# A change to a kernel

A Trainium2 kernel in raw Bass. Each change is traced through the code before it is run; then its result is given, and at the end why.

## The inputs

From the reference program:

~~~python
D_MODEL = 1024
BATCH = 1
SEQ = 256
DEPTH = 1
POOL_WINDOWS = (2, 4, 8, 16)
POOL_GROUPS = len(POOL_WINDOWS)
POOL_GROUP_W = 128
POOL_W = POOL_GROUPS * POOL_GROUP_W
GDN_HEADS = 8
GDN_DK = 128
GDN_DV = 128
GDN_W = GDN_HEADS * GDN_DK
GDN_CONV = 4
GDN_CHUNK = 64
N_BRANCH = 2
IN_SPLITS = (POOL_W,
             POOL_W + 3 * GDN_W,
             POOL_W + 4 * GDN_W,
             POOL_W + 4 * GDN_W + GDN_HEADS,
             POOL_W + 4 * GDN_W + 2 * GDN_HEADS)
IN_W = POOL_W + 4 * GDN_W + 2 * GDN_HEADS + N_BRANCH * D_MODEL
N_EXPERTS = 32
TOP_K = 4
EXPERT_HIDDEN = D_MODEL
SWIGLU_LIMIT = 7.0
SWIGLU_ALPHA = 1.702
MOE_BLOCK = 128
RMS_EPS = 1e-6
ADA_INIT_SCALE = 0.5
kernel_name = "hybrid_pool_gdn_moe_adaln"
_drawn_inputs = setup_inputs
def setup_inputs(seed: int = 0) -> dict:
    key = jax.random.key(seed)
    ks = jax.random.split(key, 26)
    L, D = DEPTH, D_MODEL
    nrm = lambda k, shape: jax.random.normal(k, shape, jnp.float32)
    fan = lambda k, shape, fan_in: nrm(k, shape) * fan_in ** -0.5
    dt = jnp.exp(jax.random.uniform(ks[11], (L, GDN_HEADS), jnp.float32,
                                    minval=math.log(1e-3), maxval=math.log(1e-1)))
    return {
        "x": nrm(ks[0], (BATCH, SEQ, D)),
        "c": nrm(ks[1], (BATCH, D)),
        "ada_w": fan(ks[2], (L, D, 6 * D), D) * ADA_INIT_SCALE,
        "ada_b": 0.01 * nrm(ks[3], (L, 6 * D)),
        "norm_mix_g": 1.0 + 0.05 * nrm(ks[4], (L, D)),
        "norm_ffn_g": 1.0 + 0.05 * nrm(ks[5], (L, D)),
        "w_in": fan(ks[6], (L, D, IN_W), D),
        "conv_w": fan(ks[7], (L, GDN_CONV, 3 * GDN_W), GDN_CONV),
        "pool_w": fan(ks[8], (L, POOL_GROUPS, POOL_GROUP_W, POOL_GROUP_W), POOL_GROUP_W),
        "pool_scale": 1.0 + 0.05 * nrm(ks[9], (L, POOL_W)),
        "a_log": jnp.log(jax.random.uniform(ks[10], (L, GDN_HEADS), jnp.float32, minval=1.0, maxval=16.0)),
        "dt_bias": dt + jnp.log(-jnp.expm1(-dt)),
        "gdn_norm_g": 1.0 + 0.05 * nrm(ks[12], (L, GDN_DV)),
        "w_pool_out": fan(ks[13], (L, POOL_W, D), POOL_W),
        "w_gdn_out": fan(ks[14], (L, GDN_W, D), GDN_W),
        "w_out": fan(ks[15], (L, D, D), D),
        "router_w": fan(ks[16], (L, D, N_EXPERTS), D),
        "router_b": 0.01 * nrm(ks[17], (L, N_EXPERTS)),
        "exp_w1": fan(ks[18], (L, N_EXPERTS, D, 2 * EXPERT_HIDDEN), D),
        "exp_b1": 0.01 * nrm(ks[19], (L, N_EXPERTS, 2 * EXPERT_HIDDEN)),
        "exp_w2": fan(ks[20], (L, N_EXPERTS, EXPERT_HIDDEN, D), EXPERT_HIDDEN),
        "exp_b2": 0.01 * nrm(ks[21], (L, N_EXPERTS, D)),
        "final_norm_g": 1.0 + 0.05 * nrm(ks[22], (D,)),
    }
def setup_inputs(seed=0):
    import zlib
    import numpy as np
    out = dict(_drawn_inputs(seed))
    spreads = {}
    factors = {'ada_b': 3.364,
     'norm_mix_g': 3.447,
     'pool_scale': 5.152,
     'a_log': 3.572,
     'gdn_norm_g': 7.455,
     'router_b': 49.232,
     'exp_b1': 64.0,
     'exp_b2': 64.0,
     'norm_ffn_g': 8.0}
    for name, (base, spread) in spreads.items():
        noise = np.random.default_rng([zlib.crc32(name.encode()), seed]).standard_normal(out[name].shape)
        drawn = base * np.exp(spread * noise) if base else spread * noise
        out[name] = __import__('jax').numpy.asarray(drawn.astype(out[name].dtype))
    for name, factor in factors.items():
        out[name] = (out[name] * factor).astype(out[name].dtype)
    return out
~~~

## The kernel

This version passes the check below. Parts that the changes do not touch are left out, as marked.

~~~python
from contextlib import ExitStack
import numpy as np
import concourse.bass as bass
from concourse import mybir
F32 = mybir.dt.float32
I32 = mybir.dt.int32
U32 = mybir.dt.uint32
ALU = mybir.AluOpType
ACT = mybir.ActivationFunctionType
AX = mybir.AxisListType
P = 128
D = 1024
# ... lines 13 to 25 left out
E = 32
TOPK = 4
SLOTS = 64
MAX_BLOCKS = E + TOPK * S // SLOTS
RING = 6
# ... lines 31 to 39 left out
ROW_C = 0
# ... lines 41 to 85 left out
def program(nc, x, c, ada_w, ada_b, norm_mix_g, norm_ffn_g, w_in, conv_w, pool_w, pool_scale, a_log,
            dt_bias, gdn_norm_g, w_pool_out, w_gdn_out, w_out, router_w, router_b, exp_w1, exp_b1,
            exp_w2, exp_b2, final_norm_g, const, out):
    with ExitStack() as ctx:
        ctx.enter_context(nc.allow_non_contiguous_dma(reason="small parameter rows"))
        def sb(name, shape, dt=F32):
            return ctx.enter_context(nc.sbuf_tensor(name, shape, dt))
        def sem(name):
            return ctx.enter_context(nc.semaphore(name))
        ring = sb("ring", [P, RING, KC, CW])
# ... lines 96 to 137 left out
        rows = work[:, 8832:8960]
# ... lines 139 to 171 left out
        b8 = region_z[:, 2:, :].rearrange("p c s -> p (c s)")
        sel = take(T * SLOTS).rearrange("p (t s) -> p t s", t=T)
        wsel = take(T * P).rearrange("p (t a s) -> p t a s", t=T, a=2)
        wselT = take(T * P)
        onehot = take(SLOTS)
        x_nat = take(512)
        xT = take(512).rearrange("p (c a s) -> p c a s", c=4, a=2)
        act_nat = take(512).rearrange("p (b n) -> p b n", b=2)
        actT = take(512).rearrange("p (b c a s) -> p b c a s", b=2, c=2, a=2)
        glu = take(512).rearrange("p (b n) -> p b n", b=2)
        lin = take(512).rearrange("p (b n) -> p b n", b=2)
        sig = take(512).rearrange("p (b n) -> p b n", b=2)
        y_nat = take(512)
        gt2_row = take(512)
        b2_rows = take(512)
        b1_rows = take(1024)
        fin_g = take(D)
        fin = q_of.rearrange("p h s -> p (h s)").rearrange("p (t d) -> p t d", t=T)
        fin_sq = xn2
        gatew_twice = region_z[:, 0, :].rearrange("p (t n) -> p t n", t=T)
        gatewT = b8[:, 1024:1280]
        blocks_row = b8[0:E, 768:896]
        upto = b8[:, 896:928]
        ends = b8[:, 928:960]
        block_cols = b8[:, 960:964]
        counts_e = b8[0:E, 964:966]
        logits = b8[:, 0:64].rearrange("p (t e) -> p t e", t=T)
        idx = b8[:, 96:112].rearrange("p (t n) -> p t n", t=T)
        mask = b8[:, 192:256].rearrange("p (t e) -> p t e", t=T)
        gatew = b8[:, 256:320].rearrange("p (t e) -> p t e", t=T)
        slot_of = b8[:, 320:384].rearrange("p (t e) -> p t e", t=T)
        each4 = b8[:, 1280:1536].rearrange("p (t r e) -> p t r e", t=T, r=TOPK)
        expw = b8[:, 452:468].rearrange("p (t n) -> p t n", t=T)
        bank = [ctx.enter_context(nc.psum_tensor(f"bank{i}", [P, 512], F32)) for i in range(8)]
        def pair(i):
            return bank[i][:, :].rearrange("p (a s) -> p a s", a=2)
        def turned(f):
            return pair((1, 2, 6, 7)[f // 2])[:, f % 2, :]
        def quad(i):
# ... lines 211 to 227 stand in the diff
        act_adarow = sem("act_adarow")
        pe_adacol = sem("pe_adacol")
        pe_rows = sem("pe_rows")
        vec_cols = sem("vec_cols")
        vec_eps = sem("vec_eps")
        act_c = sem("act_c")
        act_xsq = sem("act_xsq")
        vec_xn = sem("vec_xn")
        pe_xT = sem("pe_xT")
        vec_adastep = sem("vec_adastep")
        vec_ada = sem("vec_ada")
        pe_ada = sem("pe_ada")
        vec_hT = sem("vec_hT")
        pe_pair = sem("pe_pair")
        vec_pair = sem("vec_pair")
        act_pair = sem("act_pair")
        vec_conv = sem("vec_conv")
        act_silu = sem("act_silu")
        pe_bastrips = sem("pe_bastrips")
        act_bastrips = sem("act_bastrips")
        pe_ba = sem("pe_ba")
        vec_ba = sem("vec_ba")
        act_ba = sem("act_ba")
        vec_pooled = sem("vec_pooled")
        pe_ypool = sem("pe_ypool")
        vec_ypool = sem("vec_ypool")
        pool_sq = sem("pool_sq")
        pe_ssq = sem("pe_ssq")
        act_norm = sem("act_norm")
        vec_rnorm = sem("vec_rnorm")
        pe_norm = sem("pe_norm")
        vec_norm = sem("vec_norm")
        vec_g = sem("vec_g")
        vec_beg = sem("vec_beg")
        pe_g = sem("pe_g")
        vec_diag = sem("vec_diag")
        pe_grow = sem("pe_grow")
        pe_kk = sem("pe_kk")
        vec_darg = sem("vec_darg")
# ... lines 267 to 331 left out
        pe_hu = sem("pe_hu")
# ... lines 333 to 356 left out
        def slot_as(i, c):
            return ring[:, i, :, :].rearrange("p c n -> p (c n)").rearrange("p (c n) -> p c n", c=c)
        chunks = []
        for half in range(2):
            ada = [("ada", cut(ada_w, CW * (half + 2 * i))) for i in range(2)]
            chunks += ada if half else ada + [("qkv", cut(w_in, COL_QKV + CW * i)) for i in range(2)]
        for i in range(4):
            chunks += [("ada2", cut(ada_w, CW * (4 + i))), ("qkv", cut(w_in, COL_QKV + CW * (2 + i)))]
        chunks += [("ada2", cut(ada_w, CW * (8 + i))) for i in range(3)]
        chunks += [("pool", cut(w_in, COL_POOL)), ("ada2", cut(ada_w, CW * 11))]
        chunks += [("gate0", cut(w_in, COL_GATE + CW * i)) for i in range(2)]
        chunks += [("pool_out", w_pool_out[0].rearrange("(c p) n -> p c n", p=P))]
        chunks += [("z", cut(w_in, COL_Z + CW * i)) for i in range(2)]
        chunks += [("gate1", cut(w_in, COL_GATE + D + CW * i)) for i in range(2)]
        chunks += [("gdn_out", cut(w_gdn_out, CW * i)) for i in range(2)]
        chunks += [("w_out", cut(w_out, CW * i)) for i in range(2)]
        parts_of = {"pool_out": 4}
        chunk_no = {}
        for n, (kind, _) in enumerate(chunks):
            chunk_no.setdefault(kind, []).append(n)
        USES = len(chunks) // RING
        assert len(chunks) % RING == 0
        w1_dram = exp_w1.rearrange("l e (p c) n -> (l e) p c n", p=P)
        w2_dram = exp_w2.rearrange("l e (b h p c) n -> (l e) b p h (c n)", b=2, h=2, p=P)
        def w_slot(n, j, k):
            return ring[:, n % RING, k, j * P:(j + 1) * P]
        block = ctx.enter_context(nc.Block())
        def further_blocks(eng, body):
            eng.wait_ge(vec_route, 1)
            last = eng.value_load(blocks_i[0:1, 2 * P + E:2 * P + E + 1], min_val=E - 2, max_val=MAX_BLOCKS - 2) + 1
            with eng.Fori(1, last) as n:
                body(n)
            return last
        def at_least(eng, sem_, value):
            if not isinstance(value, int) or value > 0:
                eng.wait_ge(sem_, value)
        def expert_of(eng, n):
            return eng.value_load(blocks_i[0:1, bass.ds(n, 1)], min_val=0, max_val=E - 1)
        def first_block_of(eng, e):
            return eng.value_load(blocks_i[0:1, bass.ds(e + (2 * P - 1), 1)], min_val=1, max_val=MAX_BLOCKS - 1)
        def start_of(eng, n):
# ... lines 398 to 404 stand in the diff
            for n, (kind, src) in enumerate(chunks):
                if n >= RING:
                    sp.wait_ge(used[n % RING], n // RING)
                dst = ring[:, n % RING, :, :]
                if kind in parts_of:
                    dst = slot_as(n % RING, parts_of[kind])
                if n in chunk_no["qkv"][:2]:
                    sp.dma_start(dst[:, 0:4, :], src[:, 0:4, :]).then_inc(upper_in[n - 2], 16)
                else:
                    sp.dma_start(dst, src).then_inc(landed[n % RING], 16)
                if n == RING - 1:
                    for m in chunk_no["qkv"][:2]:
                        sp.dma_start(ring[:, m, 4:8, :], chunks[m][1][:, 4:8, :]).then_inc(landed[m], 16)
                if n == RING - 1:
                    sp.dma_start(consts[:, 2 * P + 1:CONST_W], const[:, 2 * P + 1:CONST_W]).then_inc(tables_in, 16)
# ... lines 420 to 438 stand in the diff
            stream(E - 1, first_block_of(sp, E - 1))
            for i in range(2 * T):
                cut_ = slice((i % 2) * 512, (i % 2 + 1) * 512)
                sp.wait_ge(vec_out, i + 1)
                sp.dma_start(out[0, (i // 2) * P:(i // 2 + 1) * P, cut_], fin[:, i // 2, cut_]).then_inc(out_done, 16)
            sp.wait_ge(out_done, 16 * 2 * T)
        @block.gpsimd
        def _(pool):
            pool.wait_ge(vec_hT, 1)
            pool.dma_start(pw, pool_w[0].rearrange("g p n -> p g n")).then_inc(early_in, 16)
            for i in range(2):
                pool.dma_start(wba[:, :, 16 * i:16 * i + 16], cut(w_in, COL_BA, 2 * HEADS)).then_inc(early_in, 16)
            pool.dma_start(small[:, 0:8], dt_bias[0].partition_broadcast(P)).then_inc(early_in, 16)
            pool.dma_start(small[:, 8:16], a_log[0].partition_broadcast(P)).then_inc(early_in, 16)
            pool.dma_start(rb[:, :], router_b[0].partition_broadcast(P)).then_inc(early_in, 16)
            pool.dma_start(rw[:, :, :], router_w[0].rearrange("(c p) n -> p c n", p=P)).then_inc(early_in, 16)
            for i in range(8):
                pool.wait_ge(act_silu, i + 1)
                src = qkv[:, 2 * i:2 * i + 2, :].rearrange("p a s -> p (a s)")
                nc.gpsimd.tensor_tensor(sq[:, i, :], src, src, ALU.mult).then_inc(pool_sq, 1)
            for g in range(2):
                for t in range(T):
                    pool.wait_ge(vec_l, 2 * g + t + 1)
                    nc.gpsimd.tensor_tensor(inv[:, t], decay[:, t], over_heads(const_tile("octs")),
                                            ALU.mult).then_inc(pool_off, 1)
                for t in range(T):
                    pool.wait_ge(act_decay, 4 * g + 2 + t + 1)
                    nc.gpsimd.tensor_tensor(decayT[:, t], decayT[:, t], over_heads(const_tile("causal")),
                                            ALU.mult).then_inc(pool_decay, 1)
                for i, s in enumerate(LEVELS):
                    for t in (range(T) if i else (1, 0)):
                        if i:
                            pool.wait_ge(pe_prod, 8 * g + 2 * (i - 1) + t + 1)
                        else:
                            pool.wait_ge(act_lT, 2 * g + 2 - t)
                        nc.gpsimd.tensor_tensor(off[:, t], lT[:, t], over_heads(const_tile(f"off{s}T")),
                                                ALU.mult).then_inc(pool_off, 1)
            pool.wait_ge(vec_w, 2)
            for b in range(4):
# ... lines 478 to 483 left out
        def _(act):
            act.dma_start(rows[ROW_ADA_B:ROW_ADA_B + 48, :],
# ... lines 486 to 489 left out
            for row, src, n in ((ROW_G1, norm_mix_g, 8), (ROW_G2, norm_ffn_g, 8), (ROW_POOL, pool_scale, 4),
                                (ROW_GDN, gdn_norm_g, 1)):
                act.dma_start(rows[row:row + n, :], src.rearrange("l (r n) -> (l r) n", n=P)).then_inc(rows_in, 16)
# ... lines 493 to 502 left out
            for i, n in enumerate(chunk_no["ada"]):
                act.wait_ge(used[n], 1)
# ... lines 505 to 643 left out
            def serve(n, last=False):
# ... lines 645 to 648 left out
                if not last:
# ... lines 650 to 653 left out
                if not last:
# ... lines 655 to 659 left out
            serve(further_blocks(act, serve), last=True)
# ... lines 661 to 665 left out
                                     accum_out=stat[:, 0, i:i + 1]).then_inc(act_fin, 1)
            for t in range(T):
                fin_square(2 * t)
                fin_square(2 * t + 1)
                act.wait_ge(act_fin, 2 * t + 2)
                act.wait_ge(vec_rms, t + 1)
                nc.scalar.activation(small[:, 20 + t:21 + t], stat[:, 0, 2 * t + 1:2 * t + 2], ACT.Sqrt, scale=1.0 / D,
                                     bias=small[:, 18 + t:19 + t]).then_inc(act_rms, 1)
        @block.tensor
        def _(pe):
            def arrived(n):
                pe.wait_ge(landed[n % RING], 16 * (n // RING + 1))
            done_chunk = []
            def free_slot(n):
                done_chunk.append(n)
            def carry(mm):
                if done_chunk:
                    mm.then_inc(used[done_chunk.pop() % RING], 1)
            def project(out_ap, n, j, rhs, kc=KC, w=None):
                for k in range(kc):
                    mm = nc.tensor.matmul(out_ap, w(k) if w else w_slot(n, j, k), rhs[:, k, :],
                                          start=(k == 0), stop=(k == kc - 1))
                    if k == 0:
                        carry(mm)
                return mm
            def ada_rows(i):
                n = chunk_no["ada"][i]
                arrived(n)
                at_least(pe, act_adarow, i)
                for k in range(KC):
                    j = k % 4
                    mm = nc.tensor.matmul(bank[5][32 * j:32 * j + 32, :], c_act[:, k:k + 1].to_broadcast([P, 32]),
                                          ring[:, n, k, :], start=(k < 4), stop=(k >= 4))
                mm.then_inc(used[n], 1)
            def ada_turned(i):
                pe.wait_ge(act_adarow, i + 1)
                if i == 2:
                    pe.wait_ge(vec_hT, 1)
                for f in range(4):
                    mm = nc.tensor.matmul(bank[4][:, 4 * i + f:4 * i + f + 1], ada_row[i % 2][:, f * P:(f + 1) * P],
# ... lines 706 to 713 stand in the diff
                    nc.tensor.matmul(bank[b][:, 0:P], ident, ident, start=True, stop=True)
            def turn_x_half(half):
                for f in range(4 * half, 4 * half + 4):
                    for t in range(T):
                        mm = nc.tensor.transpose(turned(f)[:, t * P:(t + 1) * P], xt[:, t, f * P:(f + 1) * P], ident)
                mm.then_inc(pe_xT, 1)
            keep_warm(16, 3)
            pe.wait_ge(act_c, 1)
            ada_rows(0)
            pe.wait_ge(vec_xn, 2)
            turn_x_half(0)
            pe.wait_ge(rows_in, 16 * 9)
            nc.tensor.transpose(bank[0][:, 0:ROWS], rows[0:ROWS, :], ident[0:ROWS, 0:ROWS])
            nc.tensor.transpose(bank[0][:, 128:128 + 96], conv_rows[0:96, :], ident[0:96, 0:96]).then_inc(pe_rows, 1)
            ada_turned(0)
            ada_rows(1)
            keep_warm(3, 3)
            ada_turned(1)
            keep_warm(4, 3)
            def ada_columns(n, out_ap):
                pe.wait_ge(vec_ada, n + 1)
                slot = chunk_no["ada2"][n] % RING
                for j in range(4):
                    mm = nc.tensor.matmul(out_ap[:, j:j + 1], ada_sum[:, n % 2, 0, j * P:(j + 1) * P],
                                          ones[:, 0:1], start=True, stop=True)
                    if j == 0:
                        mm.then_inc(used[slot], 1)
                mm.then_inc(pe_ada, 1)
            released = {}
            for i in range(12):
                released[i] = (vec_conv, i + 1)
            for i in range(2):
                released[12 + i] = (vec_pair, i + 1)
            for i in range(4):
                released[14 + i] = (act_pair, i + 1)
            def pair_of(i, n, j, rhs, kc=KC, w=None):
                if i >= 4:
                    pe.wait_ge(*released[i - 4])
                for a in range(2):
# ... lines 753 to 843 left out
            wp = slot_as(n % RING, 4)
# ... lines 845 to 1068 left out
            def mix_out(n, lo=0, hi=KC):
                t, h = n // 2, n % 2
                for k in range(lo, hi):
                    mm = nc.tensor.matmul(bank[4 + n][:, :], region_y[:, k, t * P:(t + 1) * P],
                                          ring[:, chunk_no["w_out"][h] % RING, k, :],
# ... lines 1074 to 1124 left out
            for t in range(T):
                mm = nc.tensor.matmul(bank[5][:, t * E:(t + 1) * E], const_tile("before"), mask[:, t, :],
                                      start=True, stop=(t == 0))
                if t:
                    mm = nc.tensor.matmul(bank[5][:, t * E:(t + 1) * E], ones, mask[:, 0, :], start=False, stop=True)
            mm.then_inc(pe_route, 1)
            pe.wait_ge(act_gt2, 1)
            for t in range(T):
                mm = nc.tensor.matmul(bank[6][0:E, 0:1], mask[:, t, :], ones[:, 0:1], start=(t == 0), stop=(t == 1))
            mm.then_inc(pe_route, 1)
            def gather(m):
                pe.wait_ge(vec_sel, m + 1)
                at_least(pe, act_xT, m)
                for t in range(T):
                    for h in range(2):
                        mm = nc.tensor.matmul(bank[3][h * SLOTS:(h + 1) * SLOTS, :], sel[:, t, :],
                                              h2[:, t, h * 512:(h + 1) * 512], start=(t == 0), stop=(t == T - 1))
                mm.then_inc(pe_gather, 1)
            def turn_x(m):
                pe.wait_ge(act_xnat, m + 1)
                for c in range(4):
                    mm = nc.tensor.transpose(bank[3][:, c * P:(c + 1) * P], x_nat[:, c * P:(c + 1) * P], ident)
                mm.then_inc(pe_xturn, 1)
            def turn_act(n, b):
                pe.wait_ge(vec_act, 2 * n + b + 1)
                for c in range(2):
                    mm = nc.tensor.transpose(bank[b][:, c * P:(c + 1) * P], act_nat[:, b, c * P:(c + 1) * P], ident)
                mm.then_inc(pe_actT, 1)
            def bias(n):
                pe.wait_ge(act_xT, n + 1)
                pe.wait_ge(vec_onehot, n + 1)
                for h in range(2):
                    for b in range(2):
                        nc.tensor.matmul(bank[b][h * SLOTS:(h + 1) * SLOTS, :], onehot[b * SLOTS:b * SLOTS + E, :],
                                         b1_rows[b * SLOTS:b * SLOTS + E, h * 512:(h + 1) * 512],
                                         start=True, stop=False)
            def hidden(n, q, i, b):
                c = 2 * q + i
                for h in range(2):
                    lo = b * D + h * 512
# ... lines 1165 to 1203 stand in the diff
                for t in range(T):
                    for h in range(2):
                        at = slice(h * SLOTS, (h + 1) * SLOTS)
                        mm = nc.tensor.matmul(bank[4 + 2 * t + h][:, :], wselT[at, t * P:(t + 1) * P], y_nat[at, :],
                                              start=False, stop=last, skip_group_check=True)
                    if last:
                        mm.then_inc(pe_moe, 1)
            def biases_out():
                pe.wait_ge(vec_route, 1)
                pe.wait_ge(vec_b2, 2)
                for t in range(T):
                    for h in range(2):
                        at = slice(h * SLOTS, h * SLOTS + E)
                        nc.tensor.matmul(bank[4 + 2 * t + h][:, :], gatewT[at, t * P:(t + 1) * P], b2_rows[at, :],
                                         start=True, stop=False, skip_group_check=True)
            def turn_sel(n):
                pe.wait_ge(vec_wsel, n + 1)
                for t in range(T):
                    mm = nc.tensor.transpose(bank[2][:, t * P:(t + 1) * P],
                                             wsel[:, t].rearrange("p a s -> p (a s)"), ident)
                mm.then_inc(pe_selT, 1)
            def finish_block(n, e=0):
                turn_sel(n)
                turn_act(n, 0)
                turn_x(n + 1)
                turn_act(n, 1)
                pe.wait_ge(act_selT, n + 1)
                w2_chunk(n, 0, e)
                w2_chunk(n, 1, e)
            def serve(n):
                e = expert_of(pe, n)
                bias(n)
                for q in range(4):
                    w1_chunk(n, q, e)
                gather(n + 1)
                combine(n - 1)
                finish_block(n, e)
            def serve_last(n):
                e = E - 1
                bias(n)
                w1_chunk(n, 0, e)
                w1_chunk(n, 1, e)
# ... lines 1246 to 1259 stand in the diff
            pe.wait_ge(vec_blocks, 1)
            nc.tensor.matmul(bank[6][:, 32:32 + E], blocks_row, const_tile("causal")[0:E, 0:E],
# ... lines 1262 to 1268 stand in the diff
            for i in range(2):
                mm = nc.tensor.transpose(bank[6][0:1, 64 + i * P:64 + (i + 1) * P], block_cols[:, i:i + 1], ident)
            mm.then_inc(pe_route, 1)
            w1_chunk(0, 1)
            pe.wait_ge(vec_gatew, 1)
            for t in range(T):
                mm = nc.tensor.transpose(bank[2][:, t * P:(t + 1) * P], gatew_twice[:, t, :], ident)
            mm.then_inc(pe_route, 1)
            w1_chunk(0, 2)
            w1_chunk(0, 3)
            gather(1)
            biases_out()
            finish_block(0)
            n_last = further_blocks(pe, serve)
            serve_last(n_last)
            combine(n_last, last=True)
        @block.vector
        def _(dve):
            chain = [0]
            def link(*steps):
                for ins in steps:
                    chain[0] += 1
                    ins.then_inc(vec_chain, 1)
                dve.wait_ge(vec_chain, chain[0])
            tt, ts, stt = nc.vector.tensor_tensor, nc.vector.tensor_scalar, nc.vector.scalar_tensor_tensor
            copy, recip = nc.vector.tensor_copy, nc.vector.reciprocal
            nc.vector.memset(small[:, 16:17], EPS).then_inc(vec_eps, 1)
            dve.wait_ge(act_xsq, 3)
            link(recip(stat[:, 0, 2:4], stat[:, 0, 2:4]))
            for t in range(T):
                ts(xt[:, t, :], xt[:, t, :], stat[:, 0, 2 + t:3 + t], None, ALU.mult).then_inc(vec_xn, 1)
            dve.wait_ge(pe_rows, 1)
            copy(cols[:, :], bank[0][:, 0:ROWS]).then_inc(vec_cols, 1)
            copy(conv_cols[:, :, :], bank[0][:, 128:128 + 96].rearrange("p (j b) -> p j b", j=TAPS)).then_inc(vec_cols, 1)
            dve.wait_ge(vec_cols, 2)
            def ada_sums(n, place):
                dve.wait_ge(landed[place % RING], 16 * (place // RING + 1))
                if n > 1:
                    dve.wait_ge(pe_ada, n - 1)
                w = ring[:, place % RING, :, :]
# ... lines 1309 to 1331 left out
            for i in range(12):
                dve.wait_ge(pe_pair, i + 1)
                src = pair(i % 4)
                for j in range(TAPS - 1, -1, -1):
                    shift = TAPS - 1 - j
                    steps = []
                    for a in range(2):
                        f = 2 * i + a
                        w = conv_cols[:, j, f:f + 1]
                        if shift == 0:
                            steps.append(ts(qkv[:, f, :], src[:, a, :], w, None, ALU.mult))
                        else:
                            steps.append(stt(qkv[:, f, shift:S], src[:, a, 0:S - shift], w, qkv[:, f, shift:S],
# ... lines 1345 to 1363 left out
            src, held = u_pool, (pool_a, pool_b)
            for i in range(4):
                dst, w = held[i % 2], 2 ** i
                link(tt(dst[:, i:4, w:S], src[:, i:4, w:S], src[:, i:4, 0:S - w], ALU.add),
                     copy(dst[:, i:4, 0:w], src[:, i:4, 0:w]))
                src = dst
# ... lines 1370 to 1372 left out
            for i, w in enumerate(WINDOWS):
                src = held[i % 2]
                link(tt(pool_b[:, i, 0:16], src[:, i, 0:16], counts[:, i, :], ALU.mult),
                     stt(pool_b[:, i, 16:S], src[:, i, 16:S], 1.0 / w, u_pool[:, i, 16:S], ALU.mult, ALU.subtract))
# ... lines 1377 to 1428 left out
            for g in range(2):
# ... lines 1430 to 1488 left out
                for i, s in enumerate(LEVELS):
                    for t in range(T):
# ... lines 1491 to 1494 left out
                        elif 2 * s == HALF:
# ... lines 1496 to 1581 left out
                             slot_of[:, t, bass.ds(e, 1)], None, ALU.is_equal)
                ins.then_inc(vec_sel, 1)
            def mark(e):
                ts(onehot, ones[:, 0:SLOTS], const_tile("expert")[:, bass.ds(e, 1)], None, ALU.mult)\
                    .then_inc(vec_onehot, 1)
            dve.wait_ge(pe_route, 1)
            dve.wait_ge(vec_mask, 2)
            link(stt(slot_of, bank[5][:, 0:2 * E].rearrange("p (t e) -> p t e", t=T), 1.0, mask, ALU.add, ALU.mult))
            select(0, 0)
            mark(0)
            dve.wait_ge(pe_route, 2)
            link(ts(counts_e[:, 0:1], bank[6][0:E, 0:1], float(SLOTS), 1.0, ALU.is_gt, ALU.add))
            for k in range(2, -(-S // SLOTS)):
                link(ts(counts_e[:, 1:2], bank[6][0:E, 0:1], float(SLOTS * k), None, ALU.is_gt))
                link(tt(counts_e[:, 0:1], counts_e[:, 0:1], counts_e[:, 1:2], ALU.add))
            ts(blocks_row, ones[0:E, :], counts_e[:, 0:1], None, ALU.mult).then_inc(vec_blocks, 1)
            dve.wait_ge(pe_route, 3)
            row = const_tile("row")
            link(ts(upto, bank[6][:, 32:32 + E], row, None, ALU.is_le))
            link(tt(ends, bank[6][:, 32:32 + E], upto, ALU.mult))
            link(nc.vector.tensor_reduce(block_cols[:, 0:1], upto, AX.X, ALU.add),
                 nc.vector.tensor_reduce(block_cols[:, 2:3], ends, AX.X, ALU.max))
            link(ts(block_cols[:, 0:1], block_cols[:, 0:1], float(E - 1), None, ALU.min),
                 tt(block_cols[:, 1:2], row, block_cols[:, 2:3], ALU.subtract))
            ts(block_cols[:, 1:2], block_cols[:, 1:2], float(SLOTS), float(S - SLOTS), ALU.mult, ALU.min)\
                .then_inc(vec_blocks, 1)
            dve.wait_ge(act_top, 1)
            link(nc.vector.tensor_reduce(expw[:, :, 4:5], expw[:, :, 0:4], AX.X, ALU.add))
            link(recip(expw[:, :, 4:5], expw[:, :, 4:5]))
            link(tt(expw[:, :, 0:4], expw[:, :, 0:4], expw[:, :, 4:5].to_broadcast([P, T, 4]), ALU.mult))
            link(*(tt(each4[:, t], each4[:, t], expw[:, t, 0:TOPK].unsqueeze(2).to_broadcast([P, TOPK, E]), ALU.mult)
                   for t in range(T)))
            link(*(nc.vector.tensor_reduce(gatew[:, t, :], each4[:, t].rearrange("p r e -> p e r"), AX.X, ALU.add)
                   for t in range(T)))
            dve.wait_ge(vec_gatew0, 1)
            copy(gatew_twice[:, :, 0:E], gatew)
            copy(gatew_twice[:, :, SLOTS:SLOTS + E], gatew).then_inc(vec_gatew, 1)
            dve.wait_ge(pe_route, 4)
            link(ts(small[0:1, 24:25], bank[6][0:1, 32 + E - 1:32 + E], -2.0, None, ALU.add))
            copy(blocks_i[:, 2 * P + E:2 * P + E + 1], small[0:1, 24:25])
# ... lines 1622 to 1628 stand in the diff
            ins.then_inc(vec_b2, 1)
            dve.wait_ge(pe_route, 5)
            copy(gatewT, bank[2][:, 0:S]).then_inc(vec_b2, 1)
            def gated(n, b):
                at_least(dve, vec_act, 2 * n + b - 1)
                src = bank[b][:, :].rearrange("p (i a) -> p a i", a=2)
                ts(glu[:, b, :], src[:, 0, :], LIMIT, None, ALU.min).then_inc(vec_glu, 1)
                ts(lin[:, b, :], src[:, 1, :], LIMIT, -LIMIT, ALU.min, ALU.max).then_inc(vec_lin, 1)
                dve.wait_ge(vec_lin, 4 * n + 2 * b + 1)
                stt(lin[:, b, :], lin[:, b, :], 1.0, glu[:, b, :], ALU.add, ALU.mult).then_inc(vec_lin, 1)
                dve.wait_ge(vec_lin, 4 * n + 2 * b + 2)
                dve.wait_ge(act_sig, 2 * n + b + 1)
                at_least(dve, pe_actT, 2 * n + b - 1)
                tt(act_nat[:, b, :].rearrange("q (c p) -> q p c", c=2), lin[:, b, :].rearrange("q (p c) -> q p c", c=2),
                   sig[:, b, :].rearrange("q (p c) -> q p c", c=2), ALU.mult).then_inc(vec_act, 1)
            def serve(n, last=False):
                e, start = (0, 0) if isinstance(n, int) else (expert_of(dve, n), start_of(dve, n))
                if not last:
                    e_next, start_next = expert_of(dve, n + 1), start_of(dve, n + 1)
                at_least(dve, pe_selT, n)
                for t in range(T):
                    ins = ts(wsel[:, t], slots[:, bass.ds(start, SLOTS)].unsqueeze(1).to_broadcast([P, 2, SLOTS]),
                             slot_of[:, t, bass.ds(e, 1)], gatew[:, t, bass.ds(e, 1)], ALU.is_equal, ALU.mult)
                ins.then_inc(vec_wsel, 1)
                dve.wait_ge(pe_gather, n + 1)
                if not last:
# ... lines 1655 to 1666 stand in the diff
            serve(further_blocks(dve, serve), last=True)
            def add_experts(t, half):
                cut_ = slice(half * 512, (half + 1) * 512)
                dve.wait_ge(pe_moe, t + 1)
                tt(fin[:, t, cut_], bank[4 + 2 * t + half][:, :], xt[:, t, cut_], ALU.add).then_inc(vec_fin, 1)
            def half_of_squares(t):
                dve.wait_ge(act_fin, 2 * t + 1)
                ts(small[:, 18 + t:19 + t], stat[:, 0, 2 * t:2 * t + 1], 1.0 / D, EPS, ALU.mult, ALU.add)\
                    .then_inc(vec_rms, 1)
            def scale_out(t):
                dve.wait_ge(act_rms, t + 1)
                link(recip(small[:, 22 + t:23 + t], small[:, 20 + t:21 + t]))
                for half in range(2):
                    cut_ = slice(half * 512, (half + 1) * 512)
                    stt(fin[:, t, cut_], fin[:, t, cut_], small[:, 22 + t:23 + t], fin_g[:, cut_],
                        ALU.mult, ALU.mult).then_inc(vec_out, 1)
            add_experts(0, 0)
            add_experts(0, 1)
            half_of_squares(0)
# ... lines 1686 to 1692 stand in the diff
        "dt_bias", "gdn_norm_g", "w_pool_out", "w_gdn_out", "w_out", "router_w", "router_b", "exp_w1", "exp_b1",
        "exp_w2", "exp_b2", "final_norm_g"]
_OUT = (1, S, D)
def kernel(**inputs):
    import numpy as _np
    import concourse.bacc as _bacc
    from concourse import mybir as _mybir
    from concourse.bass_utils import run_bass_kernel_spmd as _run
    nc = _bacc.Bacc("TRN2", target_bir_lowering=False, num_devices=1)
    arrays, args = {}, []
    for name in _INS:
        a = _np.ascontiguousarray(inputs[name])
        arrays[f"in_{name}_dram"] = a
        args.append(nc.dram_tensor(f"in_{name}_dram", a.shape, _mybir.dt.from_np(a.dtype), kind="ExternalInput").ap())
    arrays["in_const_dram"] = constants()
    args.append(nc.dram_tensor("in_const_dram", (P, CONST_W), _mybir.dt.float32, kind="ExternalInput").ap())
    args.append(nc.dram_tensor("out_0_dram", _OUT, _mybir.dt.float32, kind="ExternalOutput").ap())
    program(nc, *args)
    r = _run(nc, [arrays], core_ids=[0])
    return r.results[0]["out_0_dram"]
~~~

## The check

Each version is built for the chip and then run in the instruction-level simulator with its race detector on. The run must end, and the outputs must be finite and agree with the reference within bounds. A version can fail by a data race, a semaphore race, a deadlock, NaN or inf, wrong values, a read of memory that it has not written, or a refusal by the build. The simulator fills memory that was never written with NaN and refuses most reads of bytes that still belong to an earlier tile. The race detector takes semaphore waits and drains, with what follows from them, as order. Queue order serves between TensorE's matmuls and transposes, except in the row-tile case below; on another engine it does not order a compute instruction's write after an earlier compute instruction's read, whatever the distance. It also counts as data races, when nothing orders them, two engines on one PSUM bank and 32-partition quadrant, reads included; two matmuls from different row tiles of one tiling mode into one bank and quadrant; and two Pool instructions in which different Q7 cores both read or both write the same 16 partitions, the cores being counted from each operand's start partition. A wait on an engine's compute instruction covers its earlier compute instructions. Most reads of SBUF or PSUM bytes last written under another tensor's name are refused, padding included.

## Change 1, to the kernel above

~~~diff
--- before.py
+++ after.py
@@ -211,17 +211,14 @@
             return bank[i][:, :].rearrange("p (h n) -> p h n", h=HG)
         const_in = sem("const_in")
         rows_in = sem("rows_in")
-        c_in = sem("c_in")
         tables_in = sem("tables_in")
         x_in = sem("x_in")
         early_in = sem("early_in")
         b_in = sem("b_in")
-        fin_in = sem("fin_in")
-        hidden_in = sem("hidden_in")
-        last_in = sem("last_in")
         out_done = sem("out_done")
         landed = [sem(f"landed{i}") for i in range(RING)]
         upper_in = [sem(f"upper_in{i}") for i in range(2)]
+        late_in = [sem(f"late_in{i}") for i in range(RING)]
         used = [sem(f"used{i}") for i in range(RING)]
         vec_chain = sem("vec_chain")
         pe_c = sem("pe_c")
@@ -398,7 +395,7 @@
             return eng.value_load(blocks_i[0:1, bass.ds(n + P, 1)], min_val=0, max_val=S - SLOTS)
         @block.sync
         def _(sp):
-            sp.dma_start(rows[ROW_C:ROW_C + 8, :], c.rearrange("b (r n) -> (b r) n", n=P)).then_inc(c_in, 16)
+            sp.dma_start(rows[ROW_C:ROW_C + 8, :], c.rearrange("b (r n) -> (b r) n", n=P)).then_inc(const_in, 16)
             sp.dma_start(consts[:, 0:2 * P + 1], const[:, 0:2 * P + 1]).then_inc(const_in, 16)
             for t in range(T):
                 sp.dma_start(xt[:, t, :], x[0, t * P:(t + 1) * P, :]).then_inc(x_in, 16)
@@ -420,19 +417,16 @@
             def stream(e, blocks_before):
                 for s in range(RING):
                     src = w1_dram[e, :, 2 * s:2 * s + 2, :] if s < 4 else w2_dram[e, s - 4]
-                    sp.wait_ge(used[s], blocks_before + USES)
-                    if isinstance(e, int) and e == E - 1 and s in (3, 5):
-                        sp.dma_start(slot_as(s, 2)[:, 0, :], src[:, 0, :]).then_inc(landed[s], 16)
-                        sp.dma_start(slot_as(s, 2)[:, 1, :], src[:, 1, :]).then_inc(hidden_in if s == 3 else last_in, 16)
-                    else:
-                        sp.dma_start(slot_as(s, 2), src).then_inc(landed[s], 16)
+                    for i in range(2):
+                        sp.wait_ge(used[s], USES if isinstance(e, int) and e == 0 else 2 * blocks_before + (USES - 1 + i))
+                        sp.dma_start(slot_as(s, 2)[:, i, :], src[:, i, :]).then_inc(late_in[s] if i else landed[s], 16)
             stream(0, 0)
             sp.wait_ge(vec_x1, 4)
             for i in range(2):
                 at = slice(i * SLOTS, i * SLOTS + E)
                 sp.dma_start(b1_rows[at, :], exp_b1[0][:, i * D:(i + 1) * D]).then_inc(b_in, 16)
                 sp.dma_start(b2_rows[at, :], exp_b2[0][:, i * 512:(i + 1) * 512]).then_inc(b_in, 16)
-            sp.dma_start(fin_g, final_norm_g.partition_broadcast(P)).then_inc(fin_in, 16)
+            sp.dma_start(fin_g, final_norm_g.partition_broadcast(P)).then_inc(b_in, 16)
             sp.wait_ge(vec_route, 1)
             with sp.Fori(1, E - 1) as e:
                 stream(e, first_block_of(sp, e))
@@ -706,8 +700,7 @@
                                           const_tile("firsts"), start=True, stop=True)
                 if i % 2:
                     mm.then_inc(pe_adacol, 1)
-            pe.wait_ge(const_in, 16)
-            pe.wait_ge(c_in, 16)
+            pe.wait_ge(const_in, 32)
             nc.tensor.transpose(bank[7][:, 0:8], rows[ROW_C:ROW_C + 8, :], ident[0:8, 0:8]).then_inc(pe_c, 1)
             def keep_warm(times, b):
                 for _ in range(times):
@@ -1165,39 +1158,28 @@
                     mm = nc.tensor.matmul(bank[b][h * SLOTS:(h + 1) * SLOTS, :], xT[:, c % 4, c // 4, :],
                                           slot_as(q, 2)[:, i, lo:lo + 512], start=False, stop=(c == KC - 1))
                 return mm
-            def w1_chunk(n, q, e=0, last=False):
-                pe.wait_ge(landed[q], 16 * (e + USES + 1))
-                if q < 3:
-                    for i in range(2):
-                        for b in range(2):
-                            mm = hidden(n, q, i, b)
-                    mm.then_inc(used[q], 1)
-                elif last:
-                    for b in range(2):
-                        hidden(n, q, 0, b)
-                    pe.wait_ge(hidden_in, 16)
-                    hidden(n, q, 1, 0).then_inc(pe_hu, 1)
-                    hidden(n, q, 1, 1).then_inc(used[q], 1)
-                else:
-                    for i in range(2):
-                        mm = hidden(n, q, i, 0)
+            def half_arrived(s, e, i):
+                pe.wait_ge(late_in[s], 16 * (e + 1)) if i else pe.wait_ge(landed[s], 16 * (e + USES + 1))
+            def w1_chunk(n, q, e=0):
+                half_arrived(q, e, 0)
+                hidden(n, q, 0, 0)
+                hidden(n, q, 0, 1).then_inc(used[q], 1)
+                half_arrived(q, e, 1)
+                mm = hidden(n, q, 1, 0)
+                if q == 3:
                     mm.then_inc(pe_hu, 1)
-                    for i in range(2):
-                        mm = hidden(n, q, i, 1)
-                    mm.then_inc(used[q], 1)
-            def w2_chunk(n, b, e, last=False):
+                hidden(n, q, 1, 1).then_inc(used[q], 1)
+            def w2_chunk(n, b, e):
                 pe.wait_ge(act_actT, 2 * n + b + 1)
-                pe.wait_ge(landed[4 + b], 16 * (e + USES + 1))
                 for h in range(2):
-                    if last and b and h:
-                        pe.wait_ge(last_in, 16)
+                    half_arrived(4 + b, e, h)
                     for c in range(2):
                         for o in range(2):
                             lo = c * D + o * 512
                             mm = nc.tensor.matmul(bank[2][o * SLOTS:(o + 1) * SLOTS, :], actT[:, b, c, h, :],
                                                   slot_as(4 + b, 2)[:, h, lo:lo + 512],
                                                   start=(b + h + c == 0), stop=(b + h + c == 3))
-                mm.then_inc(used[4 + b], 1)
+                    mm.then_inc(used[4 + b], 1)
             def combine(n, last=False):
                 pe.wait_ge(vec_y, n + 1)
                 pe.wait_ge(act_selT, n + 1)
@@ -1246,14 +1228,14 @@
                 combine(n - 1)
                 w1_chunk(n, 2, e)
                 turn_sel(n)
-                w1_chunk(n, 3, e, last=True)
+                w1_chunk(n, 3, e)
                 keep_warm(5, 3)
                 turn_act(n, 0)
                 keep_warm(2, 3)
                 pe.wait_ge(act_selT, n + 1)
                 w2_chunk(n, 0, e)
                 turn_act(n, 1)
-                w2_chunk(n, 1, e, last=True)
+                w2_chunk(n, 1, e)
             keep_warm(2, 0)
             pe.wait_ge(pool_h2, 1)
             gather(0)
@@ -1262,7 +1244,7 @@
                              start=True, stop=True).then_inc(pe_route, 1)
             turn_x(0)
             keep_warm(2, 0)
-            pe.wait_ge(b_in, 16 * 4)
+            pe.wait_ge(b_in, 16 * 5)
             bias(0)
             w1_chunk(0, 0)
             pe.wait_ge(vec_blocks, 2)
@@ -1622,7 +1604,7 @@
             copy(blocks_i[:, 2 * P:2 * P + E], bank[6][0:1, 32:32 + E])
             copy(blocks_i[:, 0:2 * P], bank[6][0:1, 64:64 + 2 * P]).then_inc(vec_route, 1)
             dve.wait_ge(act_gt2, 1)
-            dve.wait_ge(b_in, 16 * 4)
+            dve.wait_ge(b_in, 16 * 5)
             for h in range(2):
                 at = slice(h * SLOTS, h * SLOTS + E)
                 ins = tt(b2_rows[at, :], b2_rows[at, :], gt2_row[at, :], ALU.mult)
@@ -1655,12 +1637,12 @@
                     select(e_next, start_next)
                 dve.wait_ge(pe_hu, n + 1)
                 gated(n, 0)
-                dve.wait_ge(used[3], n + USES + 1)
+                dve.wait_ge(used[3], 2 * n + (USES + 2))
                 gated(n, 1)
                 if not last:
                     dve.wait_ge(pe_gather, n + 2)
                     mark(e_next)
-                dve.wait_ge(used[5], n + USES + 1)
+                dve.wait_ge(used[5], 2 * n + (USES + 2))
                 tt(y_nat, bank[2][:, :], gt2_row, ALU.mult).then_inc(vec_y, 1)
             dve.wait_ge(vec_route, 1)
             serve(0)
@@ -1686,7 +1668,7 @@
             add_experts(1, 0)
             add_experts(1, 1)
             half_of_squares(1)
-            dve.wait_ge(fin_in, 16)
+            dve.wait_ge(b_in, 16 * 5)
             scale_out(0)
             scale_out(1)
 _INS = ["x", "c", "ada_w", "ada_b", "norm_mix_g", "norm_ffn_g", "w_in", "conv_w", "pool_w", "pool_scale", "a_log",
~~~

### Trace

1. The diff, hunk by hunk.
   - Semaphores: `c_in`, `fin_in`, `hidden_in` and `last_in` go; `late_in[0..5]` comes.
   - SP start: the load of `c` now raises `const_in`.
   - `stream`: each slot's load becomes two half loads, with waits on `used[s]` and increments of `landed[s]` or `late_in[s]`; `fin_g` raises `b_in`.
   - PE start: one wait, `const_in` at 32.
   - `w1_chunk`, `w2_chunk`: wait per half, two increments of `used` per block, new matmul order, `pe_hu` moved.
   - `serve_last`: `last=True` dropped.
   - PE and DVE: `b_in` at 80 (PE before `bias(0)`, DVE before scaling `b2_rows`).
   - DVE `serve`: `used[3]` and `used[5]` thresholds become `2 * n + (USES + 2)`.
   - DVE tail: `fin_in` replaced by `b_in` at 80.

2. `const_in`. Two SP loads, `c` rows and `consts[:, 0:2*P+1]`, each add 16. The shown wait, `pe.wait_ge(const_in, 32)`, is the full total. Could it pass with one load half landed? The Trainium skill's DMA page warns that intermediate values of a semaphore shared by two DMAs say nothing, but the full sum says both landed. 32 is the full sum, so the transpose of `rows[ROW_C:ROW_C + 8, :]` and `ident` are both covered. Whether a left-out line waits on `const_in` at 16 cannot be seen.

3. `b_in`. Increments: `b1_rows` twice, `b2_rows` twice, `fin_g` once, 5 x 16 = 80. The PE, DVE and tail waits all ask for 80, the total. Can asking for `fin_g` before `bias(0)` close a cycle? `fin_g` is issued right after the `b2_rows` load, with no wait in between, so it needs only what the other four need: `stream(0, 0)` and `vec_x1` at 4. `vec_route`, which does depend on later PE work, is waited on after it. No cycle arises. The address of `fin_g` and the moment of its write are unchanged.

4. Count at the start of `stream`. Chunks: 4 + 2 + 8 + 3 + 2 + 2 + 1 + 2 + 2 + 2 + 2 = 30, RING 6, USES = 5. Each slot's `used` ends the first phase at 5. For e = 0 both halves wait for 5, so nothing is written until every old chunk is released. The general formula would have given 4 for half 0, which would be too early; the branch `isinstance(e, int) and e == 0` prevents it. `stream(0, 0)` passes a Python int, so the branch is taken at build.

5. Counts for later experts. Each block adds two to each `used[s]`, so after B blocks it is 5 + 2B. After the half-0 release of block number B-1 it is 5 + 2(B-1) + 1 = 2B + 4. SP waits `2B + (5 - 1 + 0)` = 2B + 4 for half 0 and 2B + 5 for half 1.
   - Example B = 1 (expert 0 has one block): waits 6 and 7; PE brings 6 after half 0 of block 0 and 7 after half 1.
   - Middle, B = 20: waits 44 and 45; after 19 blocks `used` is 43, then 44, 45.
   - Last, expert 31: `first_block_of(sp, E - 1)` gives its B; e is an int 31, not 0, so the same formula holds.
   Every expert has at least one block, because `counts_e` is `is_gt ... + 1.0`, so no expert is skipped by PE.

6. Do all reads of a half precede its release? In `w1_chunk`, half 0 is read by `hidden(n, q, 0, 0)` and `hidden(n, q, 0, 1)`; the second, whose `h` loop returns its last matmul, carries the increment. Half 1 likewise, with the increment on `hidden(n, q, 1, 1)`. In `hidden` the operand is `slot_as(q, 2)[:, i, lo:lo + 512]`, so i is exactly the loaded half. In `w2_chunk` the operand is `[:, h, ...]`, and `mm.then_inc` now stands inside the `h` loop, after four matmuls. The tensor engine page states that matmuls start and complete in program order, so the increment covers the earlier ones. SP overwriting half 0 while PE reads half 1 touches disjoint bytes: `slot_as(s, 2)` splits 4096 elements into two of 2048.

7. Arrival. `landed[s]` has 80 after the first phase and gains 16 per expert; the PE wait is `16 * (e + 6)`: 96, 112, ..., 592. `late_in[s]` starts at 0; waits 16, 32, ..., 512. Could two loads be in flight on one semaphore? Half i of expert e+1 is issued only after the release in the last block of expert e, which follows PE's wait for that half's full arrival. So each semaphore has one load in flight. A second block of the same expert meets waits already satisfied, before the release, so no later increment can be mixed into it.

8. Source shapes. `src[:, i, :]` is [128, 2048] for w1, where a row is 2 * EXPERT_HIDDEN, and [128, 2048] for w2, whose `(c n)` is 2 x 1024. The destination `slot_as(s, 2)[:, i, :]` is [128, 2048]. They agree, and the mapping is that of the old whole load.

9. PSUM order. Bank 0 takes its last accumulation, c = 7, in `hidden(n, 3, 1, 0)`, which raises `pe_hu`; bank 1 ends at `hidden(n, 3, 1, 1)`, which raises `used[3]`. Does DVE then read bank 0 beside a PE write there? After `pe_hu` PE writes only bank 1, then bank 2 or 3; the next write to bank 0 is `turn_act(n, 0)`, after `vec_act` at 2n + 1. The order c6b0, c6b1, c7b0, c7b1 interleaves two groups in different banks, so the zero region of one leaves the other alone. Closed.

10. DVE thresholds. After block n, `used[3]` and `used[5]` are 5 + 2(n+1) = 2n + 7 = 2n + USES + 2. n = 0: 7; n = 10: 27. The value 2n + 6 marks half 0 only, so bank 1 and bank 2 are not read early. Any ACT wait on these semaphores stands in left-out lines.

11. Deadlock. SP issues halves in the order slot 0 half 0, half 1, slot 1, up to slot 5, the order in which both `serve` and `serve_last` consume them. SP's wait for expert e+1 depends on PE work on expert e, whose loads were all issued before. `last=True` calls of the two chunk functions are all gone from the printed code; `combine(n_last, last=True)` keeps its own parameter.

12. Builder. `2 * blocks_before + k` multiplies a loaded value; `2 * n + b + 1` already does so with the returned `last`. Two semaphores more than before; the total cannot be formed from the printed lines.

13. Weighing. The riskiest new access is the load of half 0 for the next expert while PE still reads half 1 of that slot; it is closed by `2 * blocks_before + (USES - 1 + i)` matched with the increment on `hidden(n, q, 0, 1)`. No fault was found; the remaining doubt is unseen waits on `const_in` or `used`. The forecast is a pass.

Verdict before the run: it passes the check (chance of passing: 90 in 100).

### Result

The version passed the check. It also gave the right result on a Trainium2 chip.

## Why change 1 passed

A near version failed with a semaphore race:

~~~text
SemaphoreRace: PE (I-2353) waits for semaphore $109 landed0 >= 128, which can be met by SP (I-173) (incremented it to 128) and also by SP (I-181) (incremented it to 144): on hardware the wait may pass after either.
~~~

From that version to this one (the hunks that bear on the fault; 6 others are left out):

~~~diff
--- before.py
+++ after.py
@@ -212,13 +212,12 @@
         const_in = sem("const_in")
         rows_in = sem("rows_in")
-        c_in = sem("c_in")
         tables_in = sem("tables_in")
         x_in = sem("x_in")
         early_in = sem("early_in")
         b_in = sem("b_in")
-        fin_in = sem("fin_in")
         out_done = sem("out_done")
         landed = [sem(f"landed{i}") for i in range(RING)]
         upper_in = [sem(f"upper_in{i}") for i in range(2)]
+        late_in = [sem(f"late_in{i}") for i in range(RING)]
         used = [sem(f"used{i}") for i in range(RING)]
         vec_chain = sem("vec_chain")
@@ -421,5 +420,5 @@
                     for i in range(2):
                         sp.wait_ge(used[s], USES if isinstance(e, int) and e == 0 else 2 * blocks_before + (USES - 1 + i))
-                        sp.dma_start(slot_as(s, 2)[:, i, :], src[:, i, :]).then_inc(landed[s], 16)
+                        sp.dma_start(slot_as(s, 2)[:, i, :], src[:, i, :]).then_inc(late_in[s] if i else landed[s], 16)
             stream(0, 0)
             sp.wait_ge(vec_x1, 4)
@@ -1162,5 +1160,5 @@
                 return mm
             def half_arrived(s, e, i):
-                pe.wait_ge(landed[s], 32 * e + 16 * (USES + 1 + i))
+                pe.wait_ge(late_in[s], 16 * (e + 1)) if i else pe.wait_ge(landed[s], 16 * (e + USES + 1))
             def w1_chunk(n, q, e=0):
                 half_arrived(q, e, 0)
~~~

The most fragile point is telling a slot's two half loads apart on arrival. For expert e+1, SP issues half 0 when `used[s]` reaches 2B + 4 and half 1 at 2B + 5. Both counts come from PE's work on expert e's last block, so nothing makes half 1 wait until half 0 has landed, and both can be in flight.

The line that keeps this right is `.then_inc(late_in[s] if i else landed[s], 16)`, with the matching `half_arrived`. `landed[s]` then gains 16 per expert. Its next increment is issued only after a release that follows PE's own wait on the current one; `late_in[s]` works the same way.

The near version put both halves on `landed[s]` and waited `32 * e + 16 * (USES + 1 + i)`. With USES = 5, e = 1, i = 0 that is 128. The message names exactly this: `landed0 >= 128` can be met by SP I-173 (to 128) and SP I-181 (to 144), likely expert 1's half 0 and half 1.

The rule is in the message: a wait must not be one that different increments can meet. The Trainium skill's DMA page gives the chip's side: engines finish independently, so a second DMA's early completions can fill the first one's count. The near version is not run on a chip; this version was right there.

The trace in hindsight. The forecast was right. Step 7 decided it: `landed` waits of 96 to 592, `late_in` waits of 16 to 512, and one load in flight per semaphore; these recount correctly.

Step 9 has a false sentence: "After `pe_hu` PE writes only bank 1, then bank 2 or 3". In `serve`, `combine(n - 1)` also writes `bank[4 + 2 * t + h]`, banks 4 to 7, before `turn_act(n, 0)`, and for block 0 `biases_out()` writes the same four. Bank 0 stays untouched until `turn_act`, so its conclusion stands.

Steps 2 and 10 left waits in omitted lines open, on `const_in` and by ACT; the pass shows that none broke this run. Step 12's unformed semaphore total is settled too, since the version built.

To carry over. When one load is split into two DMAs that can be in flight together, check that each has its own semaphore or that the wait asks for their full sum, and that the next increment of each semaphore is issued only after its reader's current wait has passed, or after its issuer has itself waited for the increments that this wait counts.
